# A change to a kernel

A Trainium2 kernel in Tile for eight cores. Each change is traced through the code before it is run; then its result is given, and at the end why.

## The inputs

From the reference program:

~~~python
D_MODEL = 1024
BATCH = 1
SEQ = 2048
DEPTH = 1
D_MIX = D_MODEL
GLA_WIDTH = D_MIX // 2
GLA_HEADS = 4
GLA_DK = GLA_WIDTH // 2 // GLA_HEADS
GLA_DV = GLA_WIDTH // GLA_HEADS
GLA_RANK = 16
GLA_TAU = 16.0
GLA_CHUNK = 64
DSA_WIDTH = D_MIX - GLA_WIDTH
DSA_HEADS = 8
DSA_DH = DSA_WIDTH // DSA_HEADS
DSA_PATTERN = ((128, 1), (512, 4), (2048, 16))
DSA_BLOCK = 128
REL_BUCKETS = 32
REL_MAX_DIST = 2048
D_FF = 4 * D_MODEL
EPS = 1e-6
NEG = -1e30
IN_SPLITS = (
    GLA_HEADS * GLA_DK,
    GLA_HEADS * GLA_DK,
    GLA_WIDTH,
    GLA_WIDTH,
    GLA_RANK,
    DSA_WIDTH,
    DSA_WIDTH,
    DSA_WIDTH,
)
D_IN = sum(IN_SPLITS)
kernel_name = "hymba_gla_dilated_swa_block"
_drawn_inputs = setup_float32
def setup_float32(seed: int = 0) -> dict:
    key = jax.random.key(0)
    ks = jax.random.split(key, 16)
    f32 = jnp.float32
    nrm = lambda k, shape, scale: jax.random.normal(k, shape, f32) * scale
    return {
        "x": jax.random.normal(ks[0], (BATCH, SEQ, D_MODEL), f32),
        "attn_norm_g": 1.0 + nrm(ks[1], (DEPTH, D_MODEL), 0.02),
        "w_in": nrm(ks[2], (DEPTH, D_MODEL, D_IN), D_MODEL ** -0.5),
        "gla_gate_w2": nrm(ks[3], (DEPTH, GLA_RANK, GLA_HEADS * GLA_DK), GLA_RANK ** -0.5),
        "gla_gate_b": nrm(ks[4], (DEPTH, GLA_HEADS * GLA_DK), 0.1),
        "gla_norm_g": 1.0 + nrm(ks[5], (DEPTH, GLA_WIDTH), 0.02),
        "rel_bias": nrm(ks[6], (REL_BUCKETS, DSA_HEADS), 0.1),
        "w_out": nrm(ks[7], (DEPTH, D_MIX, D_MODEL), D_MIX ** -0.5),
        "mlp_norm_g": 1.0 + nrm(ks[8], (DEPTH, D_MODEL), 0.02),
        "w_ff1": nrm(ks[9], (DEPTH, D_MODEL, D_FF), D_MODEL ** -0.5),
        "w_ff2": nrm(ks[10], (DEPTH, D_FF, D_MODEL), D_FF ** -0.5),
        "final_norm_g": 1.0 + nrm(ks[11], (D_MODEL,), 0.02),
    }
def setup_float32(seed=0):
    import zlib
    import numpy as np
    out = dict(_drawn_inputs(seed))
    spreads = {}
    factors = {'attn_norm_g': 2.97,
     'gla_gate_b': 3.05,
     'gla_norm_g': 6.558,
     'rel_bias': 6.869,
     'mlp_norm_g': 10.689,
     'final_norm_g': 7.989}
    for name, (base, spread) in spreads.items():
        noise = np.random.default_rng([zlib.crc32(name.encode()), seed]).standard_normal(out[name].shape)
        drawn = base * np.exp(spread * noise) if base else spread * noise
        out[name] = __import__('jax').numpy.asarray(drawn.astype(out[name].dtype))
    for name, factor in factors.items():
        out[name] = (out[name] * factor).astype(out[name].dtype)
    return out
def setup_inputs():
    return {k: jnp.asarray(v).astype(jnp.bfloat16) for k, v in setup_float32(0).items()}
~~~

## The kernel

This version passes the check below. Parts that the changes do not touch are left out, as marked.

~~~python
import itertools
import math
import numpy as np
import ml_dtypes
import concourse.bass as bass
from concourse import mybir
from concourse.libnrt import PhysicalAddress, get_dma_mask_from_physical, logical_to_physical_core_id
BF = mybir.dt.bfloat16
F32 = mybir.dt.float32
ACT = mybir.ActivationFunctionType
ALU = mybir.AluOpType
AX = mybir.AxisListType
RG = [list(range(8))]
EPS = 1e-6
NEG = -1e30
DIL = (1, 4, 16)
def input_shard_spec():
    return {
        "x": (None, ("core_a", "core_b", "hbm"), None),
        "rel_bias": (None, ("core_a", "core_b", "hbm")),
    }
def _bucket(dist):
    max_exact = 16
    n = np.maximum(dist, 0)
    large = max_exact + (np.log(np.maximum(n, 1) / max_exact)
                         / math.log(2048 / max_exact) * (32 - max_exact)).astype(np.int32)
    large = np.minimum(large, 31)
    return np.where(n < max_exact, n, large).astype(np.int32)
def _consts():
# ... lines 30 to 32 left out
    at = 0
    def add(name, a):
        nonlocal at
        a = np.asarray(a, np.float32)
        cols[name] = (at, at + a.shape[1])
        at += a.shape[1]
        parts.append(a)
    j, i = p[:, None], p[None, :]
    same = (j // 64) == (i // 64)
# ... lines 42 to 52 left out
    add("m3", (j // 8) == np.arange(16)[None, :])
    add("m2", (j // 32) == np.arange(4)[None, :])
    return np.concatenate(parts, 1).astype(ml_dtypes.bfloat16), cols
def _onehot():
    x = np.arange(384)
    out = np.zeros((97, 2, 384), np.float32)
    for n, s in enumerate((255 - x, x - 127)):
        ok = (s >= 0) & (s <= 128)
        out[96, n] = np.where(ok, 0.0, NEG)
        for b, d in enumerate(DIL):
            out[32 * b + _bucket(np.where(ok, s, 0) * d), n, x] = ok
    return out.reshape(97, 768).astype(ml_dtypes.bfloat16)
def kernel(tc, ins, outs):
    nc = tc.nc
    from contextlib import ExitStack
    with ExitStack() as es:
        es.enter_context(tc.manual_schedule())
        _body(tc, nc, es, ins, outs[0])
def _body(tc, nc, es, ins, out):
# ... lines 72 to 78 left out
    bdram = nc.dram_tensor("bias_vec", [6 * 384], BF)
    vdram = nc.dram_tensor("v_tok", [2048, 64], BF)
    P = es.enter_context(tc.tile_pool(name="main", bufs=1))
    W = es.enter_context(tc.tile_pool(name="work", bufs=3))
    PS = es.enter_context(tc.tile_pool(name="ps", bufs=1, space=bass.MemoryType.PSUM))
    RA = es.enter_context(tc.tile_pool(name="region", bufs=1))
# ... lines 85 to 88 left out
    def reg(r, shape, dt=BF, name=None, at=None):
        n = int(np.prod(shape[1:])) * sizes[dt]
        n = (n + 31) // 32 * 32
        if at is None:
            at = cur[r]
            cur[r] += n
        return RA.tile(shape, dt, name=name, offset=at)
    def slot(i):
        return A0 + 8192 * i if i < 6 else B0 + 8192 * (i - 6)
    held = {}
    rota = list(range(8))
    def ps(dt=F32, shape=(128, 512), hold=None):
        bank = next(b for b in rota if b not in held.values())
        rota.remove(bank)
        rota.append(bank)
        if hold is not None:
            held[hold] = bank
        return PS.tile(list(shape), dt, name="ps", offset=2048 * bank)
    def let_go(key):
        bank = held.pop(key)
        rota.remove(bank)
        rota.append(bank)
    def after(inst, dep):
        tc.add_manual_dep(inst.ins, dep.ins.name,
                          mybir.DependencyInfo(mybir.DependencyClass.Sync, mybir.DependencyReason.DATA),
                          reason="keep the DMA queues short ahead of an exchange")
    steps_of = {}
    def step(fn):
        steps_of[fn.__name__] = fn
        return fn
    def run(*names):
        for nm_ in names:
            fn, *args = nm_.split(":")
            steps_of[fn](*map(int, args))
    oh = reg("D", [128, 768], BF, name="oh", at=D0)
    bvec = reg("D", [8, 384], BF, name="bvec", at=D0 + 4608)
    relz = P.tile([128, 9], BF, name="relz")
    nc.vector.memset(relz[:], 0.0)
    nc.vector.memset(relz[96:97, 3:6], 1.0)
    gains = P.tile([32, 128], BF, name="gains")
    nc.scalar.dma_start(out=gains[0:8, :], in_=ins["attn_norm_g"][0].rearrange("(k p) -> k p", p=128))
    nc.scalar.preload_act_table_set("natural_log_exp_and_others")
    gains2 = P.tile([32, 128], BF, name="gains2")
    for b in range(3):
        nc.gpsimd.dma_start(out=relz[32 * b:32 * b + 32, 3 + b:4 + b], in_=ins["rel_bias"][:, :],
                            allow_slow_non_contiguous=True)
    cb = P.tile([128, cnp.shape[1]], BF, name="cb")
    nc.sync.dma_start(out=cb[:, 0:256], in_=cdram[:, 0:256])
    xt = P.tile([128, 2, 1024], BF, name="xt")
# ... lines 138 to 140 left out
    def C(name):
        a, b = cc_[name]
        return cb[:, a:b]
# ... lines 144 to 150 left out
    wgl = reg("A", [128, 8, 16], BF, name="wgl")
    for hh in range(2):
        for s in range(2):
            c0 = 1552 + 512 * s + 256 * hh
            nc.sync.dma_start(out=wqk[:, :, s, 256 * hh:256 * hh + 256], in_=win[:, :, c0:c0 + 256])
        if hh == 0:
            nc.sync.dma_start(out=oh[0:97, :], in_=ohdram[:, :])
    nc.sync.dma_start(out=wv[:], in_=win[:, :, 2576:3088])
    nc.sync.dma_start(out=gains2[0:8, :], in_=ins["mlp_norm_g"][0].rearrange("(k p) -> k p", p=128))
    nc.sync.dma_start(out=gains2[8:12, :], in_=ins["gla_norm_g"][0].rearrange("(k p) -> k p", p=128))
    rmask = P.tile([128, 8], F32, name="rmask")
    pid = nc.sync.partition_id()
    w2g = reg("B", [128, 256], BF, name="w2g")
    nc.vector.memset(w2g[:], 0.0)
    nc.sync.dma_start(out=w2g[0:16, :], in_=ins["gla_gate_w2"][0])
    nc.sync.dma_start(out=w2g[32:33, :], in_=ins["gla_gate_b"][0:1, :])
    epst = P.tile([128, 1], F32, name="epst")
    nc.vector.memset(epst[:], EPS)
    glT = reg("B", [128, 256], BF, name="glT")
    nc.vector.memset(glT[:], 1.0)
    stsrc = reg("B", [128, 264], BF, name="stsrc")
    nc.vector.memset(stsrc[:, 256:264], 0.0)
    va = reg("B", [128, 3, 16, 128], BF, name="va")
    kz0 = reg("B", [128, 2048], BF, name="kz0")
    kz1 = reg("B", [128, 2048], BF, name="kz1")
    L = reg("B", [128, 3, 2, 256], BF, name="L")
    Sb = reg("B", [128, 2, 256], BF, name="Sb")
    nc.gpsimd.memset(kz0[64:128, :], 0.0)
    nc.gpsimd.memset(kz1[64:128, :], 0.0)
    nc.gpsimd.memset(kz1[64:65, :], 1.0)
    nc.gpsimd.memset(va[:, :, :, 64:128], 1.0)
    nc.gpsimd.memset(L[:], 0.0)
    nc.gpsimd.memset(Sb[:], 0.0)
    def rstd(ss, n):
        r = W.tile([128, 1], F32, name="rs", tag="rs")
        nc.scalar.activation(r[:], ss, ACT.Ln, scale=1.0 / n, bias=epst[:])
        nc.scalar.activation(r[:], r[:], ACT.Exp, scale=-0.5)
        return r
    def rms(src, n):
        sq = W.tile([128, 1024], BF, name="sq", tag="sq", bufs=1)
        ss = W.tile([128, 1], F32, name="ss", tag="ss")
        nc.scalar.activation(sq[:, 0:n], src, ACT.Square, accum_out=ss[:])
        return rstd(ss[:], n)
    warm = P.tile([128, 512], BF, name="warm")
    nc.vector.memset(warm[:], 0.0)
    pwm = ps()
    for n in range(8):
        nc.tensor.matmul(pwm[:], lhsT=warm[:, 0:128], rhs=warm[:], start=True, stop=True)
    gT = P.tile([128, 20], BF, name="gT")
    gTf = P.tile([128, 20], F32, name="gTf")
    def gain_cols(src, c0, n):
        pg_ = ps(BF, (128, 20))
        nc.tensor.transpose(pg_[:, 0:n], src[0:n, :], ident[0:n, 0:n])
        nc.vector.tensor_copy(gT[:, c0:c0 + n], pg_[:, 0:n])
        nc.vector.tensor_copy(gTf[:, c0:c0 + n], pg_[:, 0:n])
# ... lines 206 to 208 left out
    rr = P.tile([128, 2], F32, name="rr")
    rq = P.tile([128, 2], F32, name="rq")
    rhi = P.tile([128, 2], BF, name="rhi")
    rlo = P.tile([128, 2], BF, name="rlo")
    for t in range(2):
# ... lines 214 to 216 left out
        for n in range(2 + t):
            nc.tensor.matmul(pwm[:], lhsT=warm[:, 0:128], rhs=warm[:], start=True, stop=True)
        nc.vector.tensor_tensor(out=nxT[:, 0:5, 128 * t:128 * t + 128], in0=pt[:, 0:5],
                                in1=gat[:, 0:5].unsqueeze(2).to_broadcast([128, 5, 128]), op=ALU.mult)
        for k in range(5, 8):
            nc.scalar.mul(nxT[:, k, 128 * t:128 * t + 128], pt[:, k, :], gTf[:, k:k + 1])
    for t in range(2):
        sq = W.tile([128, 1024], BF, name="sq", tag="sq", bufs=1)
# ... lines 225 to 228 left out
    nc.vector.tensor_tensor(out=rlo[:], in0=rr[:], in1=rhi[:], op=ALU.subtract)
    nc.vector.tensor_scalar(rq[:], rr[:], 0.125, None, op0=ALU.mult)
    qks = reg("B", [128, 8, 256], BF, name="qks")
    qk = reg("B", [128, 8, 256], BF, name="qk")
    vs = reg("B", [128, 2, 512], BF, name="vs")
    vrecv = reg("B", [128, 8, 2, 64], BF, name="vrecv")
    rb = P.tile([128, 256], F32, name="rb")
    def qk_mm(g, s_):
        pq = ps()
        for a in range(2):
            j = 2 * g + a
            for k in range(8):
                nc.tensor.matmul(pq[:, 256 * a:256 * a + 256], lhsT=wqk[:, k, s_, 128 * j:128 * j + 128],
                                 rhs=nxT[:, k, :], start=(k == 0), stop=(k == 7))
        return pq
    def qk_evac(g, s_, pq):
        for hh in range(2):
            h_ = slice(64 * hh, 64 * hh + 64)
            nc.vector.scalar_tensor_tensor(qks[64 * s_:64 * s_ + 64, 4 * g + hh:4 * g + hh + 3:2, :],
                                           pq[h_, :].rearrange("p (a f) -> p a f", a=2), 0.125 if s_ == 0 else 1.0,
                                           rb[h_].unsqueeze(1).to_broadcast([64, 2, 256]), op0=ALU.mult, op1=ALU.mult)
    pq = qk_mm(0, 0)
    pq2 = qk_mm(0, 1)
    pbv = ps()
    for n in range(2):
        nc.tensor.matmul(pbv[0:6, 0:384], lhsT=relz[0:97, 3 - 3 * n:9 - 3 * n], rhs=oh[0:97, 384 * n:384 * n + 384],
                         start=(n == 0), stop=(n == 1))
    nc.scalar.copy(bvec[0:6, :], pbv[0:6, 0:384])
    nc.sync.dma_start(out=bdram[:].rearrange("(o f) -> o f", o=6), in_=bvec[0:6, :])
    nc.sync.dma_start(out=wgl[:], in_=win[:, :, 1536:1552])
    nc.sync.dma_start(out=wgqk[:], in_=win[:, :, 0:512])
    H = reg("B", [128, 6, 256], BF, name="H")
# ... lines 261 to 276 left out
    after(nc.sync.dma_start(out=wgv[:], in_=win[:, :, 512:1024]), trig)
# ... lines 278 to 280 left out
    for t in range(2):
# ... lines 282 to 285 left out
        if t == 0:
            nc.scalar.mul(vs[:, t, :], pv_[:], rr[:, 0:1])
        else:
            nc.vector.tensor_scalar(vs[:, t, :], pv_[:], rr[:, 1:2], None, op0=ALU.mult)
    with tc.collective(replica_groups=RG, shared_outs=[vrecv[:]], sems=1, stream="v") as cc:
        inc = cc.remote_dma_broadcast_einops(vrecv[:], vs[:], remote_sem=cc.sems[0], rearrange="R p t (S e) -> S p R t e")
        cc.wait_inc(cc.sems[0], inc, acquire=[vrecv[:]])
        trig = cc.last_trigger
    after(nc.sync.dma_start(out=wgr[:], in_=win[:, :, 1024:1536]), trig)
# ... lines 295 to 299 left out
    wo = P.tile([128, 8, 1024], BF, name="wo")
    wov = ins["w_out"][0].rearrange("(k p) d -> p k d", p=128)
    gf = P.tile([128, 1024], BF, name="gf")
    glog = reg("B", [128, 2, 256], BF, name="glog")
    gq = reg("B", [128, 2, 256], BF, name="gq")
    gk = reg("B", [128, 2, 256], BF, name="gk")
    gv = reg("B", [128, 2, 512], BF, name="gv")
    sg = reg("B", [128, 2, 512], BF, name="sg")
    er = reg("D", [128, 2, 512], F32, name="er", at=D0 + 16 * 1024)
    @step
    def gl():
        pl = ps()
        for k in range(8):
            nc.tensor.matmul(pl[0:16, 0:256], lhsT=wgl[:, k, :], rhs=nxT[:, k, :], start=(k == 0), stop=(k == 7))
        nc.vector.tensor_tensor(out=glT[0:16, :], in0=pl[0:16, 0:256], in1=rb[0:16, :], op=ALU.mult)
    def gproj(t, wt, k0=0, k1=8, pj=None):
        pj = pj or ps()
        for k in range(k0, k1):
            nc.tensor.matmul(pj[:], lhsT=nxT[:, k, 128 * t:128 * t + 128], rhs=wt[:, k, :],
                             start=(k == 0), stop=(k == 7))
        return pj
    @step
    def gqk(t):
        pj = gproj(t, wgqk)
        nc.scalar.mul(gq[:, t, :], pj[:, 0:256], rq[:, t:t + 1])
        nc.scalar.mul(gk[:, t, :], pj[:, 256:512], rr[:, t:t + 1])
    @step
    def gvp(t):
        pj = gproj(t, wgv)
        nc.scalar.mul(gv[:, t, :], pj[:], rr[:, t:t + 1])
    lse = [reg("D", [128, 512], F32, name="u", at=D0 + 8192 + 2048 * t) for t in range(2)]
    gr_part = []
    @step
    def gr1(k0, k1):
        gr_part[:] = [gproj(1, wgr, k0, k1, gr_part[0] if gr_part else ps(hold="gr"))]
    @step
    def gr(t):
        pj = gr_part[0] if t else gproj(t, wgr)
        if t:
            let_go("gr")
        nc.scalar.mul(er[:, t, :], pj[:], rr[:, t:t + 1])
    @step
    def grx(t, i):
        u = lse[t]
        if i == 0 and t == 1:
            nc.vector.tensor_scalar(u[:], er[:, t, :], -85.0, None, op0=ALU.max)
        elif i == 0:
            nc.scalar.activation(u[:], er[:, t, :], ACT.Abs)
        elif i == 1:
            nc.scalar.activation(u[:], u[:], ACT.Exp, scale=-1.0)
        else:
            nc.scalar.activation(u[:], u[:], ACT.Ln, bias=1.0)
    @step
    def silu(t):
        u = lse[t]
        nc.vector.scalar_tensor_tensor(u[:], er[:, t, :], 0.0, u[:], op0=ALU.min, op1=ALU.subtract)
    @step
    def silu1(t):
        nc.scalar.activation(lse[t][:], lse[t][:], ACT.Exp, scale=-1.0 if t else 1.0)
    @step
    def silu2(t):
        u = lse[t]
        nc.gpsimd.tensor_tensor(out=sg[:, t, :], in0=er[:, t, :], in1=u[:], op=ALU.mult)
    @step
    def glg():
        pg = ps()
        for t in range(2):
            nc.tensor.matmul(pg[:, 256 * t:256 * t + 256], lhsT=glT[:, 128 * t:128 * t + 128], rhs=w2g[:],
                             start=True, stop=True)
        ga = W.tile([128, 512], F32, name="ga", tag="f512", bufs=4)
        nc.scalar.activation(ga[:], pg[:], ACT.Abs)
        nc.scalar.activation(ga[:], ga[:], ACT.Exp, scale=-1.0)
        nc.scalar.activation(ga[:], ga[:], ACT.Ln, bias=1.0)
        nc.vector.scalar_tensor_tensor(glog[:].rearrange("p t f -> p (t f)"), pg[:], 0.0, ga[:],
                                       op0=ALU.min, op1=ALU.subtract)
    def cums(spec):
        pc = ps()
        for t in range(2):
            terms = spec[t]
            for n, (cn, src) in enumerate(terms):
                nc.tensor.matmul(pc[:, 256 * t:256 * t + 256], lhsT=C(cn), rhs=glog[:, src, :],
                                 start=(n == 0), stop=(n == len(terms) - 1))
        return pc
    def expmul(pc, scale, src, name, eng=nc.gpsimd):
        e = W.tile([128, 512], F32, name="ex", tag="f512", bufs=4)
        nc.scalar.activation(e[:], pc[:], ACT.Exp, scale=scale)
        o = T[name]
        late.append(lambda: eng.tensor_tensor(out=o[:].rearrange("p t f -> p (t f)"), in0=e[:],
                                              in1=src[:].rearrange("p t f -> p (t f)"), op=ALU.mult))
    late = []
    @step
    def mults(n):
        for _ in range(n):
            late.pop(0)()
    T = {n: reg("B", [128, 2, 256], BF, name=n) for n in ("keg", "qd", "ki", "ke", "qdT", "kiT")}
    D = P.tile([128, 2, 4], F32, name="D")
    Dt = P.tile([128, 2, 2], F32, name="Dt")
    stall = reg("B", [128, 8, 264], BF, name="stall")
    @step
    def keg():
        expmul(cums([[("rev", 0), ("ones16", 1)], [("rev", 1)]]), 1.0, gk, "keg")
        run("mults:1")
        pD = ps()
        for t in range(2):
            for pr in range(2):
                c0 = pr * 4 + t * 2
                nc.tensor.matmul(pD[:, c0:c0 + 2], lhsT=glog[:, t, 128 * pr:128 * pr + 128], rhs=C("ch2"),
                                 start=True, stop=True)
        nc.scalar.activation(D[:].rearrange("p a c -> p (a c)"), pD[:, 0:8], ACT.Exp)
        nc.gpsimd.tensor_tensor(out=Dt[:], in0=D[:, :, 0:2], in1=D[:, :, 2:4], op=ALU.mult)
        nc.gpsimd.tensor_tensor(out=stsrc[:, 256:258].rearrange("p (a o) -> p a o", o=1), in0=Dt[:, :, 0:1],
                                in1=Dt[:, :, 1:2], op=ALU.mult)
    @step
    def st():
        keg = T["keg"]
        pT = ps()
        for pr in range(2):
            for t in range(2):
                nc.tensor.matmul(pT[:, 256 * pr:256 * pr + 256], lhsT=keg[:, t, 128 * pr:128 * pr + 128],
                                 rhs=gv[:, t, 256 * pr:256 * pr + 256], start=(t == 0), stop=(t == 1))
        pTv = pT[:].rearrange("p (a f) -> p a f", a=2)
        stv = stsrc[:, 0:256].rearrange("p (a f) -> p a f", a=2)
        nc.scalar.copy(stv[0:64], pTv[0:64, :, 0:128])
        nc.scalar.copy(stv[64:128], pTv[64:128, :, 128:256])
        with tc.collective(replica_groups=RG, shared_outs=[stall[:]], sems=1, stream="st") as cc:
            inc = cc.remote_dma_broadcast_einops(stall[:], stsrc[:], remote_sem=cc.sems[0], repeat="R p f -> S p R f")
            cc.wait_inc(cc.sems[0], inc, acquire=[stall[:]])
        scan_trig.append(cc.last_trigger)
        for k in (0, 4):
            after(nc.sync.dma_start(out=wo[:, k:k + 4], in_=wov[:, k:k + 4]), cc.last_trigger)
    scan_trig = []
    cum = {}
    @step
    def cum3():
        cum[0] = cum[1] = cums([[("tri64", 0)], [("tri64", 1)]])
        cum[2] = cums([[("rev64", 0)], [("rev64", 1)]])
    @step
    def dec(i):
        expmul(cum[i], -1.0 if i == 1 else 1.0, (gq, gk, gk)[i], ("qd", "ki", "ke")[i], nc.vector)
        run("mults:1")
    TR = [("qd", "qdT"), ("ki", "kiT")]
    @step
    def gtrans(i):
        src, dst = TR[i]
        pt = ps(BF, (128, 2, 256))
        for t in range(2):
            for pr in range(2):
                nc.tensor.transpose(pt[:, pr, 128 * t:128 * t + 128], T[src][:, t, 128 * pr:128 * pr + 128], ident)
        nc.vector.tensor_copy(T[dst][:], pt[:])
    Lf = reg("B", [128, 3, 2, 128], F32, name="Lf")
    Dm = P.tile([128, 8, 2], F32, name="Dm")
    Tm = reg("B", [128, 8, 256], BF, name="Tm")
    Sf = reg("B", [128, 2, 2, 128], F32, name="Sf")
    @step
    def gstate(*cs):
        pis = {c: ps() for c in cs}
        for pr in range(2):
            for c in cs:
                t, o_ = c // 2, 64 * (c % 2)
                nc.tensor.matmul(pis[c][:, 256 * pr:256 * pr + 256], lhsT=T["ke"][o_:o_ + 64, t, 128 * pr:128 * pr + 128],
                                 rhs=gv[o_:o_ + 64, t, 256 * pr:256 * pr + 256], start=True, stop=True)
        for c in cs:
            pi = pis[c]
            for hh in range(2):
                q0 = 64 * hh
                for pr in range(2):
                    src = pi[q0:q0 + 64, 256 * pr + 128 * hh:256 * pr + 128 * hh + 128]
                    prev = Sf[q0:q0 + 64, 0, pr, :] if c == 0 else Lf[q0:q0 + 64, c - 1, pr, :]
                    nc.vector.scalar_tensor_tensor(Lf[q0:q0 + 64, c, pr, :], prev, D[q0:q0 + 64, pr, c:c + 1], src,
                                                   op0=ALU.mult, op1=ALU.add)
                nc.gpsimd.tensor_copy(L[q0:q0 + 64, c, :, 128 * hh:128 * hh + 128], Lf[q0:q0 + 64, c, :, :])
    def scan_on_pool():
        g = nc.gpsimd
        g.tensor_scalar(Dm[:], stall[:, :, 256:258], -1.0, None, op0=ALU.add)
        g.tensor_tensor(out=Dm[:], in0=Dm[:], in1=rmask[:].unsqueeze(2).to_broadcast([128, 8, 2]), op=ALU.mult)
        g.tensor_scalar(Dm[:], Dm[:], 1.0, None, op0=ALU.add)
    def scan_masked(a, b):
        nc.vector.tensor_tensor(out=Tm[:, a:b], in0=stall[:, a:b, 0:256],
                                in1=rmask[:, a:b].unsqueeze(2).to_broadcast([128, b - a, 256]), op=ALU.mult)
    def scan_steps():
        g = nc.gpsimd
        for s in range(1, 7):
            prev = Tm[:, 0, :].rearrange("p (a f) -> p a f", a=2) if s == 1 else Sf[:, (s - 1) % 2]
            g.tensor_tensor(out=Sf[:, s % 2], in0=prev, in1=Dm[:, s, :].unsqueeze(2).to_broadcast([128, 2, 128]),
                            op=ALU.mult)
            g.tensor_tensor(out=Sf[:, s % 2], in0=Sf[:, s % 2], in1=Tm[:, s, :].rearrange("p (a f) -> p a f", a=2),
                            op=ALU.add)
        for hh in range(2):
            g.tensor_copy(Sb[64 * hh:64 * hh + 64, :, 128 * hh:128 * hh + 128], Sf[64 * hh:64 * hh + 64, 0])
    atts = reg("B", [128, 2, 4, 128], BF, name="atts")
    @step
    def att():
        pas = [ps(), ps()]
        for t in range(2):
            for pr in range(2):
                c0 = 256 * t + 128 * pr
                for par in range(2):
                    o_ = 64 * par
                    nc.tensor.matmul(pas[par][:, c0:c0 + 128], lhsT=T["kiT"][o_:o_ + 64, pr, 128 * t:128 * t + 128],
                                     rhs=T["qdT"][o_:o_ + 64, pr, 128 * t:128 * t + 128], start=True, stop=True)
        for par in range(2):
            nc.vector.tensor_tensor(out=atts[:, :, par:4:2, :], in0=pas[par][:].rearrange("p (t h f) -> p t h f", t=2, h=2),
                                    in1=C("amask").unsqueeze(1).unsqueeze(1).to_broadcast([128, 2, 2, 128]), op=ALU.mult)
    oa = reg("D", [128, 2, 512], BF, name="oa")
    oaT = reg("D", [128, 4, 256], BF, name="oaT")
    h1 = reg("D", [128, 2, 1024], F32, name="h1", at=D0 + 16 * 1024)
    @step
    def ogla(t):
        po = ps(hold=("po", t))
        for h in range(4):
            nc.tensor.matmul(po[:, 128 * h:128 * h + 128], lhsT=atts[:, t, h, :], rhs=gv[:, t, 128 * h:128 * h + 128],
                             start=(h == 0), stop=False, skip_group_check=True)
        for pr in range(2):
            for cl in range(2):
                c = 2 * t + cl
                nc.tensor.matmul(po[64 * cl:64 * cl + 64, 256 * pr:256 * pr + 256],
                                 lhsT=T["qdT"][:, pr, 64 * c:64 * c + 64], rhs=L[:, c - 1, pr, :] if c else Sb[:, pr, :],
                                 start=False, stop=True, skip_group_check=True)
        ssq = W.tile([128, 4], F32, name="ssq", tag="ssq")
        sq = W.tile([128, 1024], BF, name="sq", tag="sq", bufs=1)
        nc.scalar.activation(sq[:, 0:512], po[:], ACT.Square)
        nc.vector.tensor_reduce(out=ssq[:], in_=sq[:, 0:512].rearrange("p (h f) -> p h f", h=4), axis=AX.X, op=ALU.add)
        og[t] = (po, ssq)
    og = {}
    @step
    def ogla2(t):
        po, ssq = og.pop(t)
        let_go(("po", t))
        nc.scalar.activation(ssq[:], ssq[:], ACT.Ln, scale=1.0 / 128, bias=epst[:])
        nc.scalar.activation(ssq[:], ssq[:], ACT.Exp, scale=-0.5)
        for h in range(4):
            nc.vector.scalar_tensor_tensor(oa[:, t, 128 * h:128 * h + 128], po[:, 128 * h:128 * h + 128],
                                           ssq[:, h:h + 1], sg[:, t, 128 * h:128 * h + 128],
                                           op0=ALU.mult, op1=ALU.mult)
    @step
    def oaTr(t):
        pt = ps(BF, (128, 4, 128))
        for h in range(4):
            nc.tensor.transpose(pt[:, h, :], oa[:, t, 128 * h:128 * h + 128], ident)
        nc.vector.tensor_tensor(out=oaT[:, :, 128 * t:128 * t + 128], in0=pt[:],
                                in1=gg.unsqueeze(2).to_broadcast([128, 4, 128]), op=ALU.mult)
    pw = {}
    @step
    def woa(t, dh):
        p_ = pw[t, dh] = ps(hold=("pw", t, dh))
        for k in range(4):
            nc.tensor.matmul(p_[:], lhsT=oaT[:, k, 128 * t:128 * t + 128], rhs=wo[:, k, 512 * dh:512 * dh + 512],
                             start=(k == 0), stop=False, skip_group_check=True)
    run("gl")
    qkf = qk[:].rearrange("p r f -> p (r f)")
    nc.vector.tensor_copy(kz0[0:64, :], qkf[64:128, :])
    nc.gpsimd.tensor_copy(kz1[0:64, :], qkf[64:128, :])
    nc.gpsimd.tensor_copy(va[:, 0, :, 0:64], vrecv[:].rearrange("p r t e -> p (r t) e"))
    HT = reg("D", [128, 3, 256], BF, name="HT", at=D0 + 6144)
    for b in (2, 1, 0):
        ph = ps()
        nc.tensor.matmul(ph[:, 0:256], lhsT=flip, rhs=H[:, b, :], start=True, stop=True)
        nc.scalar.copy(HT[:, b, :], ph[:, 0:256])
    def tok(ap, b, blk, n=1):
        if b == 0:
            return ap[:, 128 * blk:128 * (blk + n)]
        d = DIL[b]
        v = ap.rearrange("p (i r) -> p r i", r=d)
        if b == 1:
            return v[:, blk // 4, 128 * (blk % 4):128 * (blk % 4 + n)]
        return v[:, blk, 0:128]
    nm = P.tile([128, 48], F32, name="nm")
    junk = [reg("D", [128, 256], BF, name="jk%d" % i, at=D0 + 12288 + 512 * i) for i in range(6)]
    jn = itertools.cycle(junk)
    def pass1(b, blks, w, on_pe):
        n = len(blks)
        pz = ps()
        if on_pe:
            nc.tensor.matmul(pz[:, 0:w * n].rearrange("p (a f) -> p a f", a=n), lhsT=flip,
                             rhs=H[:, b, 256 - w:256].unsqueeze(1).to_broadcast([128, n, w]),
                             start=True, stop=False, skip_group_check=True)
        for a, blk in enumerate(blks):
            rhs = tok(kz0[:], b, blk - 1, 2) if w == 256 else tok(kz0[:], b, blk)
            nc.tensor.matmul(pz[:, w * a:w * a + w], lhsT=tok(qkf, b, blk), rhs=rhs, start=not on_pe, stop=True,
                             skip_group_check=True)
        c0 = 16 * b + blks[0]
        if on_pe:
            st_ = (blks[1] - blks[0]) if n > 1 else 1
            nc.vector.tensor_reduce(out=nm[:, c0:c0 + (n - 1) * st_ + 1:st_],
                                    in_=pz[:, 0:w * n].rearrange("p (a f) -> p a f", a=n), axis=AX.X, op=ALU.max)
            return
        for a, blk in enumerate(blks):
            c0 = 16 * b + blk
            nc.vector.tensor_tensor_reduce(out=next(jn)[:, 0:w], in0=pz[:, w * a:w * a + w], in1=HT[:, b, 256 - w:256],
                                           scale=1.0, scalar=-3e38, op0=ALU.add, op1=ALU.max, accum_out=nm[:, c0:c0 + 1])
    steps = [(2, [4 * g + a for a in range(4)], 128) for g in range(4)]
    steps += [(1, [0, 4, 8, 12], 128)]
# ... lines 592 to 595 left out
    steps += [(0, [15], 256)]
    fills = {0: ["gqk:0"], 2: ["glg"], 4: ["gqk:1"], 7: ["keg"], 9: ["gvp:0"], 12: ["gvp:1"], 14: ["st"]}
    for n_, st_ in enumerate(steps):
        pass1(*st_, False)
        run(*fills.get(n_, []))
    ms2 = P.tile([128, 4, 4, 4], BF, name="ms2")
    nc.vector.tensor_tensor(out=ms2[:],
                            in0=nm[:, 16:32].rearrange("p (r c) -> p r c", r=4).unsqueeze(3).to_broadcast([128, 4, 4, 4]),
                            in1=C("m2").unsqueeze(1).unsqueeze(1).to_broadcast([128, 4, 4, 4]), op=ALU.mult)
    ms3 = reg("B", [128, 16, 16], BF, name="ms3")
    nc.vector.tensor_tensor(out=ms3[:], in0=nm[:, 32:48].unsqueeze(2).to_broadcast([128, 16, 16]),
                            in1=C("m3").unsqueeze(1).to_broadcast([128, 16, 16]), op=ALU.mult)
    run("gr:0", "grx:0:0", "grx:0:1", "grx:0:2")
    scan_on_pool()
    z2, z3 = C("z2"), C("z3")
    run("gr1:0:2")
    pm = ps()
    for r_ in range(4):
        nc.tensor.matmul(pm[:, 0:16], lhsT=z2[:, 4 - r_:132 - r_], rhs=ms2[:, r_].rearrange("p c i -> p (c i)"),
                         start=(r_ == 0), stop=(r_ == 3))
    run("gr1:2:3")
    pm3 = ps()
    for r_ in range(16):
        nc.tensor.matmul(pm3[:, 0:16], lhsT=z3[:, 16 - r_:144 - r_], rhs=ms3[:, r_], start=(r_ == 0), stop=(r_ == 15))
    nM = P.tile([128, 16], BF, name="nM")
    nc.vector.tensor_tensor(out=nM[:], in0=nm[:, 0:16], in1=pm[:, 0:16], op=ALU.max)
    scan_masked(0, 2)
    nc.vector.tensor_tensor(out=nM[:], in0=nM[:], in1=pm3[:, 0:16], op=ALU.max)
    scan_masked(2, 4)
    run("cum3")
    pbs = [ps(), ps()]
    for a in range(4):
        for g in range(4):
            nc.tensor.matmul(pbs[g % 2][32 * g:32 * g + 32, 128 * a:128 * a + 128],
                             lhsT=nM[:, 4 * g + a:4 * g + a + 1].to_broadcast([128, 32]), rhs=ident,
                             start=True, stop=True, skip_group_check=True)
    for g in range(4):
        dst, src = qkf[64:65, 512 * g:512 * g + 512], pbs[g % 2][32 * g:32 * g + 1, :]
        if g % 2:
            nc.vector.tensor_scalar(dst, src, -1.0, None, op0=ALU.mult)
        else:
            nc.scalar.mul(dst, src, -1.0)
    scan_masked(4, 7)
    scan_steps()
    run("gr1:3:8", "dec:0", "dec:1", "dec:2")
    ot = []
    def p2_scores(b, items):
        pz = ps()
        n = len(items)
        w = 128 * items[0][1]
        tot = sum(128 * nq for _, nq in items)
        if tot == n * w:
            nc.tensor.matmul(pz[:, 0:tot].rearrange("p (a f) -> p a f", a=n), lhsT=flip,
                             rhs=H[:, 3 + b, 0:w].unsqueeze(1).to_broadcast([128, n, w]),
                             start=True, stop=False, skip_group_check=True)
        at = 0
        for a, (blk, nq) in enumerate(items):
            w_ = 128 * nq
            if tot != n * w:
                nc.tensor.matmul(pz[:, at:at + w_], lhsT=flip, rhs=H[:, 3 + b, 0:w_], start=(a == 0), stop=False,
                                 skip_group_check=True)
            nc.tensor.matmul(pz[:, at:at + w_], lhsT=tok(kz1[:], b, blk), rhs=tok(qkf, b, blk, nq),
                             start=False, stop=(a == n - 1), skip_group_check=True)
            at += w_
        pt = W.tile([128, 512], BF, name="pt", tag="pt", bufs=4)
        nc.scalar.activation(pt[:, 0:tot], pz[:, 0:tot], ACT.Exp)
        return pt
    def acc(o, v, p, start=False):
        nc.tensor.matmul(o, lhsT=v, rhs=p, start=start, stop=False, skip_group_check=True)
    def p2_values(b, items, pt):
        if not ot:
            ot.extend(ps(hold=("ot", g)) for g in range(4))
        at = -128 * items[0][1]
        last_nq = items[0][1]
        for a, (blk, nq) in enumerate(items):
# ... lines 671 to 676 left out
            elif b == 1:
                r_, c_ = blk // 4, blk % 4
                for q_ in range(nq):
                    acc(ot[c_ + q_][:, r_::4], v, pt[:, at + 128 * q_:at + 128 * q_ + 128])
            elif nq == 2 and blk % 4 != 3:
                acc(ot[blk // 4][:, 128 * (blk % 4):128 * (blk % 4) + 256], v, pt[:, at:at + 256])
            else:
                for q_ in range(nq):
                    qb = blk + q_
                    acc(ot[qb // 4][:, 128 * (qb % 4):128 * (qb % 4) + 128], v, pt[:, at + 128 * q_:at + 128 * q_ + 128])
    ob = reg("D", [64, 8, 256], BF, name="ob")
    obf = ob[:].rearrange("p r f -> p (r f)")
    obr = reg("D", [64, 8, 256], BF, name="obr")
    obT = reg("D", [128, 4, 256], BF, name="obT")
    def norm(g, parts=1):
        rd = W.tile([128, 512], F32, name="rd", tag="f512", bufs=4)
        nc.scalar.activation(rd[0:64, :], ot[g][64:128, :], ACT.Ln)
        n = 512 // parts
        for c0 in range(0, 512, n):
            nc.scalar.activation(rd[0:64, c0:c0 + n], rd[0:64, c0:c0 + n], ACT.Exp, scale=-1.0)
        for c0 in range(0, 512, n):
            nc.vector.tensor_tensor(out=obf[:, 512 * g + c0:512 * g + c0 + n], in0=ot[g][0:64, c0:c0 + n],
                                    in1=rd[0:64, c0:c0 + n], op=ALU.mult)
        let_go(("ot", g))
    items = [(2, [(4 * g + a, 1) for a in range(4)]) for g in range(4)]
    for g in range(4):
        if g < 3:
            items += [(1, [(4 * r_ + g, 2), (4 * r_ + 4 + g, 2)]) for r_ in (0, 2)]
        else:
            items += [(1, [(4 * r_ + 3, 1) for r_ in range(4)])]
        items += [(0, [(4 * g, 2), (4 * g + 1, 2)]), (0, [(4 * g + 2, 2), (4 * g + 3, 2 if g < 3 else 1)])]
    done_at = {items.index((0, [(4 * g + 2, 2), (4 * g + 3, 2)])): (g,) for g in range(3)}
    fills = {1: ["gtrans:0"], 2: ["gr:1", "gtrans:1", "silu:0"], 4: ["att"],
             5: ["grx:1:0"], 6: ["gstate:0:1", "silu1:0"], 7: ["silu2:0", "grx:1:1"],
             8: ["gstate:2", "grx:1:2"], 10: ["silu1:1", "silu2:1"], 11: ["ogla:0"], 12: ["ogla2:0"],
             13: ["ogla:1"], 14: ["ogla2:1"], 16: ["oaTr:0"], 17: ["oaTr:1"]}
    pend = []
    for n_, it in enumerate(items):
        pend.append((n_, it, p2_scores(*it)))
        if n_ - 3 in done_at and n_ < 18:
            norm(*done_at[n_ - 3])
        if len(pend) > 2:
            m_, i_, p_ = pend.pop(0)
            p2_values(*i_, p_)
        if n_ == 17:
            norm(2)
        run(*fills.get(n_, []))
    for m_, i_, p_ in pend:
        p2_values(*i_, p_)
    norm(3, 2)
    with tc.collective(replica_groups=RG, shared_outs=[obr[:]], sems=1, stream="ob") as cc:
        inc = cc.remote_dma_broadcast_einops(obr[:], ob[:], remote_sem=cc.sems[0], rearrange="R p S f -> S p R f")
        cc.wait_inc(cc.sems[0], inc, acquire=[obr[:]])
        trig = cc.last_trigger
    run("woa:0:0", "woa:1:0", "woa:0:1", "woa:1:1")
    obrv = obr[:].rearrange("p (j two) f -> p two j f", two=2)
    for j in (0, 2):
# ... lines 734 to 737 left out
    hT = P.tile([128, 8, 256], BF, name="hT")
    rt = P.tile([128, 2, 2], F32, name="rt")
    hbs = [W.tile([128, 1024], BF, name="hb", tag="xn", bufs=2) for t in range(2)]
    def wob(t, dh):
        for k in range(4):
            nc.tensor.matmul(pw[t, dh][:], lhsT=obT[:, k, 128 * t:128 * t + 128], rhs=wo[:, 4 + k, 512 * dh:512 * dh + 512],
                             start=False, stop=(k == 3), skip_group_check=True)
    def resid(t, dh, dst):
        sl = slice(512 * dh, 512 * dh + 512)
        if ("pw", t, dh) in held and dst is not hbs[t]:
            let_go(("pw", t, dh))
        nc.vector.tensor_tensor(out=dst[:, sl], in0=pw[t, dh][:], in1=xt[:, t, sl], op=ALU.add)
    def to_hT(t, dh, dve, act):
        pt = ps(BF, (128, 4, 128))
        for k in range(4):
            kk = 4 * dh + k
            nc.tensor.transpose(pt[:, k, :], hbs[t][:, 128 * kk:128 * kk + 128], ident)
        d0 = 4 * dh
        if dve:
            nc.vector.tensor_tensor(out=hT[:, d0:d0 + dve, 128 * t:128 * t + 128], in0=pt[:, 0:dve],
                                    in1=gm[:, d0:d0 + dve].unsqueeze(2).to_broadcast([128, dve, 128]), op=ALU.mult)
        for k in range(dve, 4):
            nc.scalar.mul(hT[:, d0 + k, 128 * t:128 * t + 128], pt[:, k, :], gTf[:, 8 + d0 + k:9 + d0 + k])
    for t, dh in ((0, 0), (1, 0), (0, 1)):
        wob(t, dh)
        resid(t, dh, h1[:, t])
        sl = slice(512 * dh, 512 * dh + 512)
        nc.scalar.copy(hbs[t][:, sl], h1[:, t, sl])
    to_hT(0, 0, 4, 0)
    wob(1, 1)
# ... lines 768 to 774 left out
    for fb in range(8):
        w_ = reg("A", [128, 8, 512], BF, name="w1t", at=slot(fb))
        d = nc.sync.dma_start(out=w_[:], in_=w1v[:, :, 512 * fb:512 * fb + 512])
        after(d, trig if fb >= 4 else scan_trig[0])
        w1t.append(w_)
    w2t = []
    for kb in range(6):
        w_ = reg("A", [128, 4, 1024], BF, name="w2t", at=slot(kb + 8))
        after(nc.sync.dma_start(out=w_[:], in_=w2v[:, 4 * kb:4 * kb + 4]), trig)
# ... lines 784 to 786 left out
    at = [B0 + 64 * 1024]
    def tail(shape, dt, name):
        a_ = at[0]
        at[0] += int(np.prod(shape[1:])) * sizes[dt]
        return reg("B", shape, dt, name=name, at=a_)
# ... lines 792 to 796 left out
    for m in (64, 32):
        n = 128 // m
        for h in range(n):
            nc.sync.dma_start(out=gfx[m][m * h:m * h + m],
                              in_=ins["final_norm_g"][8 * m * h:8 * m * h + 8 * m].partition_broadcast(m))
        nc.vector.tensor_reduce(fold[m][:, 0], ident.rearrange("p (n j) -> p j n", n=n), axis=AX.X, op=ALU.add)
        for h in range(1, n):
            nc.gpsimd.tensor_copy(fold[m][:, h], fold[m][:, 0])
    for g, (j0, m) in enumerate(groups):
        for h in range(128 // m):
            nc.gpsimd.tensor_copy(hx[g][m * h:m * h + m, :], h1[j0:j0 + m, 1, 8 * m * h:8 * m * h + 8 * m])
    for fb in range(8):
        pfs = [ps(), ps()]
# ... lines 810 to 812 left out
        for f2, f1, k in order:
            fo = 256 * f2 + 128 * f1
            nc.tensor.matmul(pfs[f2][:, 256 * f1:256 * f1 + 256], lhsT=w1t[fb][:, k, fo:fo + 128], rhs=hT[:, k, :],
                             start=(k == 0 and f1 == 0), stop=(k == 7), skip_group_check=True)
        for f2 in range(2):
            pf = pfs[f2]
            rl = W.tile([128, 512], BF, name="rl", tag="rl")
            nc.scalar.activation(rl[:], pf[:], ACT.Relu)
            a0 = 4 * fb + 2 * f2
            nc.vector.tensor_tensor(out=aT[:, a0:a0 + 2, :].rearrange("p a f -> p (a f)"), in0=rl[:], in1=rl[:],
                                    op=ALU.mult)
        if fb < 2:
            w_ = reg("A", [128, 4, 1024], BF, name="w2t", at=slot(fb))
            nc.sync.dma_start(out=w_[:], in_=w2v[:, 24 + 4 * fb:28 + 4 * fb])
            w2t.append(w_)
        if fb == 2:
            for t in range(2):
                r = rms(h1[:, t, :], 1024)
                nc.vector.tensor_tensor(out=rt[:, t, 0:1], in0=r[:], in1=r[:], op=ALU.mult)
            for g, (j0, m) in enumerate(groups):
                for h in range(128 // m):
# ... lines 834 to 844 left out
    with tc.collective(replica_groups=RG, shared_outs=landing, sems=8, stream="y") as cc:
        ss = W.tile([128, 4], F32, name="ss2", tag="ss2")
        def finish(dst, py, rs, ac):
            nc.vector.scalar_tensor_tensor(dst, py, rs, dst, op0=ALU.mult, op1=ALU.add)
            sq = W.tile([128, 1024], BF, name="sq", tag="sq", bufs=1)
            nc.scalar.activation(sq[:, 0:dst.shape[-1]], dst, ACT.Square, accum_out=ac)
        for dh in range(2):
# ... lines 852 to 857 left out
            if dh == 0:
                nc.vector.tensor_scalar(ss[:, 0:1], ss[:, 0:1], 1.0 / 1024, EPS, op0=ALU.mult, op1=ALU.add)
                hg = W.tile([128, 512], F32, name="hg", tag="f512", bufs=4)
                nc.gpsimd.tensor_tensor(out=hg[:], in0=h1[:, 0, 0:512], in1=gf[:, 0:512], op=ALU.mult)
        r = W.tile([128, 1], F32, name="rs", tag="rs")
# ... lines 863 to 868 left out
        def close(g, py):
            m = groups[g][1]
            w, cut = 8 * m, 4 * m
            ssx[g] = W.tile([128, 4], F32, name="ss2", tag="ss2")
            hgx[g] = W.tile([128, 512], F32, name="hg", tag="f512", bufs=4)
            finish(hx[g][:], py[:, 0:w], rtx[g][:, 0:1], ssx[g][:, 0:1])
            nc.vector.tensor_tensor(out=hgx[g][:, 0:cut], in0=hx[g][:, 0:cut], in1=gfx[m][:, 0:cut], op=ALU.mult)
        def scale(g):
            m = groups[g][1]
            w, cut = 8 * m, 4 * m
            pss = ps()
            nc.tensor.matmul(pss[:, 0:1], lhsT=fold[m][:].rearrange("p h j -> p (h j)"), rhs=ssx[g][:, 0:1],
                             start=True, stop=True)
            r = W.tile([128, 1], F32, name="rs", tag="rs")
            nc.scalar.activation(r[:], pss[:, 0:1], ACT.Ln, scale=1.0 / 1024, bias=epst[:])
            nc.scalar.activation(r[:], r[:], ACT.Exp, scale=-0.5)
            nc.scalar.mul(yox[g][:, 0:cut], hgx[g][:, 0:cut], r[:])
            nc.vector.scalar_tensor_tensor(yox[g][:, cut:w], hx[g][:, cut:w], r[:], gfx[m][:, cut:w],
                                           op0=ALU.mult, op1=ALU.mult)
# ... lines 888 to 898 left out
        for arm in tc.SwitchCoreId([mybir.EngineType.Pool, mybir.EngineType.SP]):
# ... lines 900 to 903 left out
            root = PhysicalAddress.from_phys(phys[0], node_id=node)
            def send(i, dst, src):
                cc.remote_dma(dst, src, remote_sem=cc.sems[2 * i + (me > 3)], pid=root.pnc,
                              routing_id=root.rid, dma_engine_mask=masks[me])
# ... lines 908 to 915 left out
                def got(i, rs, dst, n=1):
                    g = int(rs.start == 4)
                    inc = sum(bin(m_).count("1") for m_ in masks[rs])
                    cc.wait_inc(cc.sems[2 * i + g], n * inc, acquire=[dst])
# ... lines 920 to 940 left out
~~~

## The check

Each version is built for the chip and then run in the instruction-level simulator with its race detector on. The run must end, and the outputs must be finite and agree with the reference within bounds. A version can fail by a data race, a semaphore race, a deadlock, NaN or inf, wrong values, a read of memory that it has not written, or a refusal by the build. The simulator fills memory that was never written with NaN and refuses most reads of bytes that still belong to an earlier tile. Tile gives a tile its slot at its first write; tiles of one tag take their slots in the order in which the code first writes them, while other ready work may be reordered; a deadlock over slots is found when the kernel is built.

## Change 1, to the kernel above

~~~diff
--- before.py
+++ after.py
@@ -173,14 +173,12 @@
     va = reg("B", [128, 3, 16, 128], BF, name="va")
     kz0 = reg("B", [128, 2048], BF, name="kz0")
     kz1 = reg("B", [128, 2048], BF, name="kz1")
-    L = reg("B", [128, 3, 2, 256], BF, name="L")
-    Sb = reg("B", [128, 2, 256], BF, name="Sb")
+    L = reg("B", [128, 3, 2, 128], BF, name="L")
+    Sb = reg("B", [128, 2, 128], BF, name="Sb")
     nc.gpsimd.memset(kz0[64:128, :], 0.0)
     nc.gpsimd.memset(kz1[64:128, :], 0.0)
     nc.gpsimd.memset(kz1[64:65, :], 1.0)
     nc.gpsimd.memset(va[:, :, :, 64:128], 1.0)
-    nc.gpsimd.memset(L[:], 0.0)
-    nc.gpsimd.memset(Sb[:], 0.0)
     def rstd(ss, n):
         r = W.tile([128, 1], F32, name="rs", tag="rs")
         nc.scalar.activation(r[:], ss, ACT.Ln, scale=1.0 / n, bias=epst[:])
@@ -413,14 +411,14 @@
     def st():
         keg = T["keg"]
         pT = ps()
-        for pr in range(2):
-            for t in range(2):
-                nc.tensor.matmul(pT[:, 256 * pr:256 * pr + 256], lhsT=keg[:, t, 128 * pr:128 * pr + 128],
-                                 rhs=gv[:, t, 256 * pr:256 * pr + 256], start=(t == 0), stop=(t == 1))
-        pTv = pT[:].rearrange("p (a f) -> p a f", a=2)
-        stv = stsrc[:, 0:256].rearrange("p (a f) -> p a f", a=2)
-        nc.scalar.copy(stv[0:64], pTv[0:64, :, 0:128])
-        nc.scalar.copy(stv[64:128], pTv[64:128, :, 128:256])
+        for t in range(2):
+            for pr in range(2):
+                for hh in range(2):
+                    nc.tensor.matmul(pT[64 * hh:64 * hh + 64, 128 * pr:128 * pr + 128],
+                                     lhsT=keg[:, t, 128 * pr + 64 * hh:128 * pr + 64 * hh + 64],
+                                     rhs=gv[:, t, 256 * pr + 128 * hh:256 * pr + 128 * hh + 128],
+                                     start=(t == 0 and pr == 0), stop=(t == 1), skip_group_check=True)
+        nc.scalar.copy(stsrc[:, 0:256], pT[:, 0:256])
         with tc.collective(replica_groups=RG, shared_outs=[stall[:]], sems=1, stream="st") as cc:
             inc = cc.remote_dma_broadcast_einops(stall[:], stsrc[:], remote_sem=cc.sems[0], repeat="R p f -> S p R f")
             cc.wait_inc(cc.sems[0], inc, acquire=[stall[:]])
@@ -456,18 +454,17 @@
         for pr in range(2):
             for c in cs:
                 t, o_ = c // 2, 64 * (c % 2)
-                nc.tensor.matmul(pis[c][:, 256 * pr:256 * pr + 256], lhsT=T["ke"][o_:o_ + 64, t, 128 * pr:128 * pr + 128],
-                                 rhs=gv[o_:o_ + 64, t, 256 * pr:256 * pr + 256], start=True, stop=True)
+                for hh in range(2):
+                    nc.tensor.matmul(pis[c][64 * hh:64 * hh + 64, 128 * pr:128 * pr + 128],
+                                     lhsT=T["ke"][o_:o_ + 64, t, 128 * pr + 64 * hh:128 * pr + 64 * hh + 64],
+                                     rhs=gv[o_:o_ + 64, t, 256 * pr + 128 * hh:256 * pr + 128 * hh + 128],
+                                     start=True, stop=True, skip_group_check=True)
         for c in cs:
-            pi = pis[c]
-            for hh in range(2):
-                q0 = 64 * hh
-                for pr in range(2):
-                    src = pi[q0:q0 + 64, 256 * pr + 128 * hh:256 * pr + 128 * hh + 128]
-                    prev = Sf[q0:q0 + 64, 0, pr, :] if c == 0 else Lf[q0:q0 + 64, c - 1, pr, :]
-                    nc.vector.scalar_tensor_tensor(Lf[q0:q0 + 64, c, pr, :], prev, D[q0:q0 + 64, pr, c:c + 1], src,
-                                                   op0=ALU.mult, op1=ALU.add)
-                nc.gpsimd.tensor_copy(L[q0:q0 + 64, c, :, 128 * hh:128 * hh + 128], Lf[q0:q0 + 64, c, :, :])
+            for pr in range(2):
+                prev = Sf[:, 0, pr, :] if c == 0 else Lf[:, c - 1, pr, :]
+                nc.vector.scalar_tensor_tensor(Lf[:, c, pr, :], prev, D[:, pr, c:c + 1],
+                                               pis[c][:, 128 * pr:128 * pr + 128], op0=ALU.mult, op1=ALU.add)
+            nc.gpsimd.tensor_copy(L[:, c], Lf[:, c])
     def scan_on_pool():
         g = nc.gpsimd
         g.tensor_scalar(Dm[:], stall[:, :, 256:258], -1.0, None, op0=ALU.add)
@@ -484,8 +481,7 @@
                             op=ALU.mult)
             g.tensor_tensor(out=Sf[:, s % 2], in0=Sf[:, s % 2], in1=Tm[:, s, :].rearrange("p (a f) -> p a f", a=2),
                             op=ALU.add)
-        for hh in range(2):
-            g.tensor_copy(Sb[64 * hh:64 * hh + 64, :, 128 * hh:128 * hh + 128], Sf[64 * hh:64 * hh + 64, 0])
+        g.tensor_copy(Sb[:], Sf[:, 0])
     atts = reg("B", [128, 2, 4, 128], BF, name="atts")
     @step
     def att():
@@ -512,9 +508,12 @@
         for pr in range(2):
             for cl in range(2):
                 c = 2 * t + cl
-                nc.tensor.matmul(po[64 * cl:64 * cl + 64, 256 * pr:256 * pr + 256],
-                                 lhsT=T["qdT"][:, pr, 64 * c:64 * c + 64], rhs=L[:, c - 1, pr, :] if c else Sb[:, pr, :],
-                                 start=False, stop=True, skip_group_check=True)
+                for hh in range(2):
+                    q0 = 64 * hh
+                    nc.tensor.matmul(po[64 * cl:64 * cl + 64, 256 * pr + 128 * hh:256 * pr + 128 * hh + 128],
+                                     lhsT=T["qdT"][q0:q0 + 64, pr, 64 * c:64 * c + 64],
+                                     rhs=L[q0:q0 + 64, c - 1, pr, :] if c else Sb[q0:q0 + 64, pr, :],
+                                     start=False, stop=True, skip_group_check=True)
         ssq = W.tile([128, 4], F32, name="ssq", tag="ssq")
         sq = W.tile([128, 1024], BF, name="sq", tag="sq", bufs=1)
         nc.scalar.activation(sq[:, 0:512], po[:], ACT.Square)
@@ -635,9 +634,9 @@
             nc.vector.tensor_scalar(dst, src, -1.0, None, op0=ALU.mult)
         else:
             nc.scalar.mul(dst, src, -1.0)
+    run("gr1:3:8", "dec:0", "dec:1", "dec:2")
     scan_masked(4, 7)
     scan_steps()
-    run("gr1:3:8", "dec:0", "dec:1", "dec:2")
     ot = []
     def p2_scores(b, items):
         pz = ps()
@@ -706,7 +705,7 @@
             items += [(1, [(4 * r_ + 3, 1) for r_ in range(4)])]
         items += [(0, [(4 * g, 2), (4 * g + 1, 2)]), (0, [(4 * g + 2, 2), (4 * g + 3, 2 if g < 3 else 1)])]
     done_at = {items.index((0, [(4 * g + 2, 2), (4 * g + 3, 2)])): (g,) for g in range(3)}
-    fills = {1: ["gtrans:0"], 2: ["gr:1", "gtrans:1", "silu:0"], 4: ["att"],
+    fills = {1: ["gr:1"], 2: ["gtrans:0", "gtrans:1", "silu:0"], 4: ["att"],
              5: ["grx:1:0"], 6: ["gstate:0:1", "silu1:0"], 7: ["silu2:0", "grx:1:1"],
              8: ["gstate:2", "grx:1:2"], 10: ["silu1:1", "silu2:1"], 11: ["ogla:0"], 12: ["ogla2:0"],
              13: ["ogla:1"], 14: ["ogla2:1"], 16: ["oaTr:0"], 17: ["oaTr:1"]}
~~~

### Trace

1. Hunks in order.
 - L becomes [128,3,2,128] and Sb [128,2,128]; their zeroing memsets go. Later region "B" tiles move down 2048 bytes.
 - st: eight 64-column matmuls into one bank `pT`, columns 0:256; one ScalarE copy to stsrc.
 - gstate: four 64x128 matmuls per chunk into `pis[c]`; full-height state update into Lf; a plain copy to L.
 - scan_steps: one copy of Sf slot 0 to Sb.
 - ogla: each state product splits into two matmuls with K=64, by hh, into bank `po`.
 - "gr1:3:8" and the three dec steps move above scan_masked(4, 7) and scan_steps.
 - fills: gr:1 moves from trip 2 to trip 1, gtrans:0 from 1 to 2.

2. L and Sb without memset. Does a read touch unwritten bytes? gstate writes `L[:, c]`, all 128 partitions and both pr, for c = 0, 1 (trip 6) and c = 2 (trip 8). ogla:0 at trip 11 reads c-1 = 0 and Sb; ogla:1 at trip 13 reads c-1 = 1 and 2. `g.tensor_copy(Sb[:], Sf[:, 0])` covers all of Sb, and s=6 writes Sf slot 0 last. Every byte read is written first, under its own name.

3. Region "B" offsets. L shrinks from 3*2*256*2 = 3072 to 1536 bytes, Sb from 1024 to 512. Tiles behind them move down. Fixed slots (8192 bytes each) and the tail at B0 + 64 KiB stay, so which old tile lies under which weight slot changes. The tiles that move (qks, gv, T, stall, Lf, Tm, Sf, atts and the like) have their last printed uses by trip 17, before the "ob" exchange, while the w2t loads that overlap them carry `after(..., trig)`. Slots 6 and 7 cover offsets 0 to 16384, which hold w2g, glT, stsrc, va and the start of kz0, all ahead of L and unmoved. No new cycle is visible.

4. st flags. Order of trips: (t,pr,hh) = (0,0,0) start, writes partitions 0:64, columns 0:128, clearing quadrants 0 and 1 of the bank. (0,0,1) start, partitions 64:128, clears quadrants 2 and 3. (0,1,0) and (0,1,1) have no start: columns 128:256, bits clear, so overwrite. The t=1 trips find bits set and add; last is (1,1,1). The Trainium skill's PSUM page says `first_mm` clears the bank over the quadrants written, and that later groups on disjoint columns then overwrite, which is this pattern. Row use: K=128 always, so only column tiles differ, and those may share a bank on disjoint partitions.
 Mapping: partition 64hh.. and column 128pr get head 2pr+hh from keg columns 128pr+64hh and gv columns 128(2pr+hh). The old copies placed `pTv[0:64,:,0:128]` and `pTv[64:128,:,128:256]` in the same cells. Equal.

5. gstate. c=0: t=0, o_=0; c=1: o_=64; c=2: t=1, o_=0. Operands are K=64 at base o_, both sides alike. Every matmul has start=True over a single product. The pr=1 start clears bits, not the pr=0 data, so VectorE reads sound values. Row tiles: `pis = {c: ps() for c in cs}` gives each c a bank of its own, and o_ is fixed per c. So bank pis[0] sees only row tile 0 and pis[1] only row tile 64. Row tiles do not mix in one bank here.
 The update `Lf[:, c, pr, :]` from prev [128,128], D [128,1] and PSUM [128,128] has one PSUM tensor; all start at partition 0. Legal.

6. Moved dec block. dec reads cum banks from cum3 and gq, gk; all exist earlier. It allocates no bank. Each expmul appends one entry that `run("mults:1")` pops at once. scan_masked(4, 7) still precedes scan_steps, and scan_masked(0, 2) and (2, 4) stand earlier, so Tm rows 0..6 are written before use. gr1:3:8 continues the held "gr" bank. Only order on the queues changes.

7. fills. At trip 1 gr:1 uses gr_part[0], frees "gr" in the list, then reads the bank; no ps() lies between, and a later owner of the bank depends on that read through tile release. Trip 2: p2_values first takes four "ot" banks, then gtrans:0 and gtrans:1 take two of the four others. att at trip 4 still follows both transposes; gr:1 still precedes grx:1:0 at trip 5. Closed.

8. ogla, the matmuls into `po`. First four, h=0..3: K=128, M=128, start at h=0 only, so columns 128h each end with bits set. Then the state part for t=0:
 - pr=0, cl=0, hh=0: `T["qdT"][0:64, 0, 0:64]` with `Sb[0:64, 0, :]`, output po[0:64, 0:128]: row tile 0, column tile 0.
 - pr=0, cl=0, hh=1: qdT[64:128, 0, 0:64] with Sb[64:128, 0, :], output po[0:64, 128:256]: row tile 64, column tile 0.
 - middle, pr=0, cl=1, hh=1: rows 64:128, output po[64:128, 128:256].
 - last, pr=1, cl=1, hh=1: rows 64:128, output po[64:128, 384:512].
 Arithmetic: the removed zero half contributed nothing, so head 2pr+hh gets the same sum. Base partitions of lhsT and rhs agree. Values are right if the writes land.

9. Can the first two write the same bank at the same time? Both target bank `po`, quadrants 0 and 1, from different row tiles. The page on TensorE says that tiles at distinct row groups run concurrently, starts about 4 ns apart; each streams 128 columns. The PSUM page states that different row tiles may not access one bank at the same time and software must synchronise them, and that such a pair in one bank and quadrant raises the collision error at 4 or more fp32 columns. Here it is 128 columns.

10. Does anything order them? They are consecutive on the same engine. No semaphore lies between: the tile dependencies give two TensorE instructions queue order only, which does not suffice across row tiles, and no wait is written by hand. The removed version used `T["qdT"][:, pr, ...]`, K=128, one row tile, so the padded L and Sb kept the pair from arising. In att, which also uses row bases 64*par, the code has `pas = [ps(), ps()]`, one bank per row tile; gstate likewise. Only ogla mixes them in one bank. The suspicion follows through to a PSUM bank conflict, in each of ogla:0 and ogla:1, on every schedule since both matmuls are adjacent on one queue.

11. Remaining: in ogla, ScalarE Square on `po` and the VectorE reads keep their dependencies on the matmuls. Lines left out of _consts, p2_values and pass1 do not touch this bank's writers, so the finding does not need them.

12. Weighing: unwritten reads, flags, layout and step order all close. One fault remains: unsynchronised K=64 matmuls at rows 0 and 64 into bank `po` in ogla. Values would agree if the simulator took them one by one, so the remaining doubt is whether the overlap is reported. The forecast is a PSUM bank conflict at ogla:0, first between hh=0 and hh=1 of pr=0, cl=0.

Verdict before the run: it fails with a data race (chance of passing: 24 in 100).

### Result

The version failed with a data race.

~~~text
concourse.bass_interp.WorkerRaceCondition: Worker process crashed during simulation: 1 (exit code 1), 2 (exit code 1), 3 (exit code 1), 4 (exit code 1), 5 (exit code 1), 6 (exit code 1), 7 (exit code 1), 8 (exit code 1)
Worker 1 raised bass_rust.PsumBankConflict: PSUM bank conflict (core 0): PE WRITE(ps_958) and the earlier PE WRITE(ps_958) both use PSUM bank 5, partitions 0-31, and nothing orders them: the earlier instruction is PE instruction #886 and engine PE is only synchronized with PE instructions through #842. PSUM collision: two Tensor Engine matmuls from different row tiles (stationary operands at SBUF partitions 0 and 64, tiling mode 64x64) write the same PSUM bank quadrant (partitions 0-63 and 0-63) without ordering. The PE array runs different row tiles of one tiling mode concurrently; on trn2 th [cut]
Prior Instruction I-963 :  PE Matmult wait:S[Pool_88]>=25 out=[dt.float32@ps_958_set:[[512, 64], [1, 128]]] in=[dt.bfloat16@Sb_156_set:[[256, 64], [1, 128]], dt.bfloat16@qdT_377_set:[[512, 64], [1, 64]]] start_tensor_calc=False stop_tensor_calc=True tile_size=(64, 64) tile_position=(0, 0) ldweights=False  layer=timed_kernel
Current Instruction I-964 :  PE Matmult out=[dt.float32@ps_958_set+128:[[512, 64], [1, 128]]] in=[dt.bfloat16@Sb_156_set+16384:[[256, 64], [1, 128]], dt.bfloat16@qdT_377_set+32768:[[512, 64], [1, 64]]] start_tensor_calc=False stop_tensor_calc=True tile_size=(64, 64) tile_position=(64, 0) ldweights=False  layer=timed_kernel
Prior Instruction Traceback:
File "kernel.py", line 70, in kernel
_body(tc, nc, es, ins, outs[0])
File "kernel.py", line 722, in _body
run(*fills.get(n_, []))
File "kernel.py", line 122, in run
steps_of[fn](*map(int, args))
File "kernel.py", line 513, in ogla
~~~

## Trying a fix

Steps 9 and 10 found it: I-963 and I-964 are the pr=0, cl=0 products in `ogla`, stationary partitions 0 and 64, both writing `ps_958`, bank 5; the message is cut after them. The repair must give each row tile its own bank, as `att` does, keeping the unpadded states.

~~~diff
--- before.py
+++ after.py
@@ -502,8 +502,9 @@
     @step
     def ogla(t):
-        po = ps(hold=("po", t))
+        po = [ps(hold=("po", t, hh)) for hh in range(2)]
         for h in range(4):
-            nc.tensor.matmul(po[:, 128 * h:128 * h + 128], lhsT=atts[:, t, h, :], rhs=gv[:, t, 128 * h:128 * h + 128],
-                             start=(h == 0), stop=False, skip_group_check=True)
+            o0 = 128 * (h // 2)
+            nc.tensor.matmul(po[h % 2][:, o0:o0 + 128], lhsT=atts[:, t, h, :], rhs=gv[:, t, 128 * h:128 * h + 128],
+                             start=(h < 2), stop=False, skip_group_check=True)
         for pr in range(2):
             for cl in range(2):
@@ -511,5 +512,5 @@
                 for hh in range(2):
                     q0 = 64 * hh
-                    nc.tensor.matmul(po[64 * cl:64 * cl + 64, 256 * pr + 128 * hh:256 * pr + 128 * hh + 128],
+                    nc.tensor.matmul(po[hh][64 * cl:64 * cl + 64, 128 * pr:128 * pr + 128],
                                      lhsT=T["qdT"][q0:q0 + 64, pr, 64 * c:64 * c + 64],
                                      rhs=L[q0:q0 + 64, c - 1, pr, :] if c else Sb[q0:q0 + 64, pr, :],
@@ -517,5 +518,6 @@
         ssq = W.tile([128, 4], F32, name="ssq", tag="ssq")
         sq = W.tile([128, 1024], BF, name="sq", tag="sq", bufs=1)
-        nc.scalar.activation(sq[:, 0:512], po[:], ACT.Square)
+        for hh in range(2):
+            nc.scalar.activation(sq[:, 256 * hh:256 * hh + 256], po[hh][:, 0:256], ACT.Square)
         nc.vector.tensor_reduce(out=ssq[:], in_=sq[:, 0:512].rearrange("p (h f) -> p h f", h=4), axis=AX.X, op=ALU.add)
         og[t] = (po, ssq)
@@ -524,10 +526,12 @@
     def ogla2(t):
         po, ssq = og.pop(t)
-        let_go(("po", t))
+        for hh in range(2):
+            let_go(("po", t, hh))
         nc.scalar.activation(ssq[:], ssq[:], ACT.Ln, scale=1.0 / 128, bias=epst[:])
         nc.scalar.activation(ssq[:], ssq[:], ACT.Exp, scale=-0.5)
         for h in range(4):
-            nc.vector.scalar_tensor_tensor(oa[:, t, 128 * h:128 * h + 128], po[:, 128 * h:128 * h + 128],
-                                           ssq[:, h:h + 1], sg[:, t, 128 * h:128 * h + 128],
+            o0, s0 = 128 * (h // 2), 2 * (h % 2) + h // 2
+            nc.vector.scalar_tensor_tensor(oa[:, t, 128 * h:128 * h + 128], po[h % 2][:, o0:o0 + 128],
+                                           ssq[:, s0:s0 + 1], sg[:, t, 128 * h:128 * h + 128],
                                            op0=ALU.mult, op1=ALU.mult)
     @step
~~~

Each `po` bank now sees only one row tile of the 64x64 mode, and its first K=128 product clears it. At trips 11 to 13 three "ot" banks and two "po" banks are held, so three remain for the rotation. Sums of squares are stored by hh then pr, and `s0` reads them so. The residual risk is a later fault hidden by this conflict, such as wrong values from the packed layout; it looks small. Chance of passing: 88 in 100.

The patched version passed the check.

The pass confirms that one bank per row tile removes the conflict, and that the repacked sums of squares are read in the right order; the patched version was not run on a chip. The patch cures the fault and keeps the unpadded `L` and `Sb`. It gives up one more held bank per `ogla` step and a single Square call. The "At trips 11 to 13" of the try is inexact: `ogla2:0` frees both "po" banks at the end of trip 12, `ogla:1` takes two at the end of trip 13, and the scores of trip 14 are still placed with five banks held. The "must" of the try is too strict: a wait between the writes of the two row tiles would also meet the rule. No other printed place needs mending.

## Why change 1 failed

The deciding rule is in the Trainium skill's PSUM page: different row tiles of one tiling mode may not write one bank quadrant without ordering, and disjoint columns do not help. In the original kernel the zeroed, double-width `L` and `Sb` protected these lines, because one K=128 product spans all rows.

A chip would be harmed: the skill reports error 1004 for such writes at 4 or more fp32 columns, and here there are 128.

The trace in hindsight. The forecast was right. Step 8 set down the row and column tiles, and steps 9 and 10 decided the case by asking whether two row tiles write one bank and whether a wait orders them. Step 3 is wrong on one point: `qk` and `H` are also region "B" tiles behind `L` and move, and `p2_scores` still reads both (`qk` as `qkf`) at trip 18, so not every moved tile has its last use by trip 17. Those uses still come before the "ob" exchange, so the step's conclusion stands. Step 11 misplaces one gap: `pass1` is printed whole, and the left-out lines 592 to 595 belong to the list of its calls. The result settles step 12's doubt, "whether the overlap is reported". The conflict in `ogla:1` was not reached by the failing run. The patched version keeps the unpadded states, the new st and gstate matmuls and the moved steps, which supports the conclusions of steps 2 to 7 in the simulator.

To carry over. Wherever matmuls use different row tiles of the array, as when a zero-padded K=128 matmul is split into K=64 halves at partitions 0 and 64, check whether they write the same PSUM bank and quadrant with no wait between them, even at disjoint columns.
